# A change to a kernel

A Trainium2 kernel in raw Bass. Each change is traced through the code before it is run; then its result is given, and at the end why.

## The inputs

From the reference program:

~~~python
D_MODEL = 1024
BATCH = 1
SEQ = 256
DEPTH = 2
GRID_W = 64
CTX_LEN = 256
Q_BLOCK = 128
ROPE_BASE = 10000.0
EPS = 1e-6
MLA_HEADS = 8
MLA_NOPE = 64
MLA_ROPE = 32
MLA_QK = MLA_NOPE + MLA_ROPE
MLA_V = 64
MLA_Q_RANK = 384
MLA_KV_RANK = 256
GQA_HEADS = 8
GQA_KV_HEADS = 2
GQA_GROUP = GQA_HEADS // GQA_KV_HEADS
GQA_DIM = 64
FOUR_GROUPS = 4
FOUR_GROUP_DIM = 128
FOUR_WIDTH = FOUR_GROUPS * FOUR_GROUP_DIM
D_FF = 2816
CONV_W = 3
N_BRANCH = 3
KV_COLS = MLA_KV_RANK + MLA_ROPE + 2 * GQA_KV_HEADS * GQA_DIM
Q_COLS = MLA_Q_RANK + GQA_HEADS * GQA_DIM
FOUR_START = KV_COLS + Q_COLS
GATE_START = FOUR_START + FOUR_WIDTH
IN_COLS = GATE_START + N_BRANCH * D_MODEL
A_HEADS = 8
A_HEAD_DIM = 64
A_WIDTH = A_HEADS * A_HEAD_DIM
DILATED_PATTERNS = ((128, 1), (512, 4), (2048, 16))
A_HALF_STEPS = 64
A_BLOCK = 64
REL_BUCKETS = 32
REL_MAX_DISTANCE = 1024
B_HEADS = 4
B_KEY_DIM = 128
B_VAL_DIM = 256
B_K_WIDTH = B_HEADS * B_KEY_DIM
B_V_WIDTH = B_HEADS * B_VAL_DIM
CHUNK = 32
def setup_inputs(seed=0):
    out = dict(first_inputs(seed))
    for name, value in second_inputs(seed + 1).items():
        if name != "x":
            out[name + "_2"] = value
    return out
def setup_inputs(seed=0):
    import zlib
    import numpy as np
    out = dict(_drawn_inputs(seed))
    spreads = {}
    factors = {'ctx': 2.968,
     'b_mod': 3.808,
     'g_norm1': 8.0,
     'g_norm2': 6.056,
     'g_cq': 8.0,
     'g_ckv': 8.0,
     'g_qn_mla': 8.0,
     'g_kn_mla': 8.0,
     'g_qn_gqa': 8.0,
     'g_kn_gqa': 8.0,
     'conv_b': 8.0,
     'gla_gate_up_2': 2.674,
     'gla_gate_bias_2': 7.741,
     'gla_norm_2': 28.764,
     'hgrn_lower_bounds_2': 8.0,
     'hgrn_norm_2': 25.542,
     'rel_bias_2': 8.0}
    for name, (base, spread) in spreads.items():
        noise = np.random.default_rng([zlib.crc32(name.encode()), seed]).standard_normal(out[name].shape)
        drawn = base * np.exp(spread * noise) if base else spread * noise
        out[name] = __import__('jax').numpy.asarray(drawn.astype(out[name].dtype))
    for name, factor in factors.items():
        out[name] = (out[name] * factor).astype(out[name].dtype)
    return out
~~~

## The kernel

This version passes the check below. Parts that the changes do not touch are left out, as marked.

~~~python
from contextlib import ExitStack
import concourse.bass as bass
import numpy as np
from concourse import mybir
F32 = mybir.dt.float32
F32R = mybir.dt.float32r
U32 = mybir.dt.uint32
ALU = mybir.AluOpType
ACT = mybir.ActivationFunctionType
AX = mybir.AxisListType
P = 128
D = 1024
# ... lines 13 to 53 left out
MERGE_ROWS = 18
SLOT = MERGE_ROWS * P
COLS = 256
CHUNK8 = KD * COLS
# ... lines 58 to 75 left out
class Units:
# ... lines 77 to 87 left out
    def made_now(self):
        return self.made if self.loop is None else self.loop[0] * self.loop[1] + self.made
    def reads_now(self, b, back=0):
        n = self.reads[b] - back
        return n if self.loop is None or not self.loop[2][b] else self.loop[0] * self.loop[2][b] + n
# ... lines 93 to 103 left out
class Tally:
# ... lines 105 to 109 left out
    def now(self, back=0):
        n = self.n - back
        return n if self.loop is None else self.loop[0] * self.loop[1] + n
# ... lines 113 to 147 left out
def two_block_kernel(nc, a, out):
    ctx = ExitStack()
    with ctx:
# ... lines 151 to 165 left out
        eps = sb("eps", [P, 4])
# ... lines 167 to 271 left out
        x_loaded, ctx_loaded, loaded = sem("x_loaded"), sem("ctx_loaded"), sem("loaded")
# ... lines 273 to 277 left out
        dve_done, act_done = sem("dve_done"), sem("act_done")
# ... lines 279 to 283 left out
        zeros_ready, gains_ready, tables_ready, gqa_ready = sem("zeros_ready"), sem("gains_ready"), sem("tables_ready"), sem("gqa_ready")
        roots_ready, xn_ready = sem("roots_ready"), sem("xn_ready")
# ... lines 286 to 309 left out
        def _(pe):
            u = Units()
            ring = Ring(landed)
            fine = Tally(fine_ready)
# ... lines 314 to 322 left out
            def split_weights(k, n, loads=1):
                ring.next(loads)
                p = fine.n % PAIRS
                pe.wait_ge(fine_ready, fine.next())
                slot_release.append(("fine", fine.n))
                return [w[:, p, 0:k * n].rearrange("p (k n) -> p k n", k=k) for w in (w_co, w_fi)]
            def begin():
                b = u.bank()
                if u.loop is not None or u.reads[b] > 1:
# ... lines 332 to 336 left out
            def evacuated(reads=None):
                for b in range(GEMM_BANKS):
                    if u.reads[b]:
                        pe.wait_ge(bank_read[b], u.reads_now(b) if reads is None else reads[b])
            def seen_next(s, by=1):
                pe.wait_ge(s, seen[s].next(by))
            def enter_loop(i, units, events, loads, split):
                u.enter(i, units, events)
                ring.enter(i, loads)
                fine.enter(i, len(loads) if split else 0)
            def leave_loop(times):
# ... lines 348 to 350 left out
                for turn in range(1, times):
                    slot_release.extend([(kind, v + turn * (n if kind == "fine" else events)) for kind, v in body])
                for c in (u, ring, fine):
# ... lines 354 to 360 left out
            def three(o, stationary, moving, first, last):
                (sc, sf), (mc, mf) = stationary, moving
                nc.tensor.matmul(o, sc, mc, start=first, stop=False)
# ... lines 364 to 371 left out
            def token_rows(o, acts, a0, t, w, k_rows, n, first, last):
                for k in range(k_rows):
                    mm = three(o, [v[:, a0 + k, t * P:(t + 1) * P] for v in acts], [v[:, k, 0:n] for v in w],
                               first and k == 0, last and k == k_rows - 1)
# ... lines 376 to 403 left out
            def mod_product(w=None):
                own = w is None
# ... lines 406 to 440 left out
            def norm(nt, project=False, started=0):
                for t in range(nt):
# ... lines 443 to 449 left out
                if project:
                    seen_next(h_ready)
                    token_product(hT, nt - 1, w, COLS)
                else:
                    pe.wait_ge(h_ready, seen[h_ready].next(nt))
# ... lines 455 to 597 left out
            def merge(l):
# ... lines 599 to 607 left out
                with pe.Fori(0, KD // 2) as i:
                    enter_loop(i, 12, 14, [3, 4, 3, 4], True)
                    for _ in range(2):
                        first = split_weights(MERGE_ROWS, P, 3)
                        for b in range(2):
                            gate([(first, 8 * b + k) for k in range(KD)])
                        second = split_weights(MERGE_ROWS, P, 4)
                        gate([(first, 16), (first, 17)] + [(second, k) for k in range(6)])
                        for b in range(3):
                            ps = begin()
                            for k in range(4):
# ... lines 619 to 622 left out
                                mm = three(o, [v[:, 6 + 4 * b + k, :] for v in second], acts, k == 0, k == 3)
# ... lines 624 to 643 left out
            def ffn_down(l):
                nt = items_of(l)
                made = seen[m_done].n
                parts_n = len(DOWN_ROWS)
                with pe.Fori(0, D // WIDE) as i:
                    enter_loop(i, nt, parts_n - 1 + nt, [1] * parts_n, True)
                    k0, accs = 0, []
                    for part, rows in enumerate(DOWN_ROWS):
                        w = split_weights(rows, WIDE)
                        pe.wait_ge(m_done, made + k0 + rows)
                        for t in range(nt):
# ... lines 655 to 698 left out
            def turn_x(*updates):
                for t in range(2):
                    pe.wait_ge(x_done, updates[t])
# ... lines 702 to 860 left out
        def _(act):
# ... lines 862 to 864 left out
            done = Tally(act_done)
            seen = {s: Tally(s) for s in (x_done, h_ready, raw_ready, ssh_ready, max_done, pT_done, mid_ready, lng_ready,
                                          f_ready, d_ready, scan_read, ln_root, y_ready)}
            sent = {s: Tally(s) for s in (exp_done, pT_copied)}
            act.dma_start(sheets[0:KD, C_SHEET, :], a["c"][0].rearrange("(k p) -> k p", p=P)).then_inc(first_loaded, 16)
            act.dma_start(sheets[KD:2 * KD, C_SHEET, :], a["c_ctx"].rearrange("(k p) -> k p", p=P)).then_inc(first_loaded, 16)
            act.dma_start(ident[:, :], a["c_ident"]).then_inc(first_loaded, 16)
            act.dma_start(x_tok[:, 0:2, :], a["x"][0].rearrange("(t p) d -> p t d", p=P)).then_inc(x_loaded, 16)
            def take():
                b = u.bank()
                act.wait_ge(gemm_done, u.event())
                return b, pb[b]
            def skip(n=1):
                for _ in range(n):
                    u.bank()
                    u.event()
            def read(ins, b):
                ins.then_inc(bank_read[b], 1)
            def step(ins):
                ins.then_inc(act_done, 1)
                done.next()
            def settle():
                act.wait_ge(act_done, done.now())
            def evacuated():
                for b in range(GEMM_BANKS):
                    if u.reads[b]:
                        act.wait_ge(bank_read[b], u.reads_now(b))
            def seen_next(s, by=1):
                act.wait_ge(s, seen[s].next(by))
            def copy_out(dst, m=P, n=512):
                b, ps = take()
                read(nc.scalar.copy(dst, ps[0:m, 0:n]), b)
            def split(size, loads=1, ahead=0):
                s, v = ring.next(loads)
                act.wait_ge(landed[s], v)
                act.wait_ge(gemm_done, u.made_now() + ahead)
                p = coarse.n % PAIRS
                nc.scalar.copy(w_co[:, p, 0:size], raw_w[:, s, 0:size]).then_inc(coarse_ready, 1)
                coarse.next()
            def coarse_of(dst):
                b, ps = take()
                n = dst.shape[1] * dst.shape[2]
                nc.scalar.copy(dst, ps[:, 0:n].rearrange("p (k t) -> p k t", k=dst.shape[1])).then_inc(act_coarse, 1)
            mod_chunks = [0]
            def mod_chunk(last=False):
                if mod_chunks[0]:
                    skip()
                if not last:
                    ring.next()
                    skip()
                    mod_chunks[0] += 1
            def sqrt_table():
                step(nc.scalar.activation(small[:, 94:95], eps[:, 0:1], ACT.Sqrt))
            def squares_of_x(tiles, updates=None):
                for t in tiles:
                    if updates:
                        act.wait_ge(x_done, updates - len(tiles) + t + 1)
                    step(nc.scalar.activation(squares[:, t * D:(t + 1) * D], x_tok[:, t, :], ACT.Square, accum_out=small[:, t:t + 1]))
            def roots_of_x(t0, t1):
                nc.scalar.activation(small[:, 4 + t0:4 + t1], small[:, t0:t1], ACT.Sqrt, scale=1.0 / D,
                                     bias=eps[:, 0:1]).then_inc(roots_ready, 1)
            def norm(l, second, nt, updates):
# ... lines 927 to 936 stand in the diff
                    if t >= 2:
                        act.wait_ge(h_ready, before + t - 1)
                    b, ps = take()
                    for k in range(4):
                        m = nc.scalar.activation(affine[:, t % 2, k, :], ps[:, k * P:(k + 1) * P], ACT.Identity,
                                                 scale=mod_gain[:, l, second, k, t // 2:t // 2 + 1],
                                                 bias=mod_t[:, l, 3 * KD * second + k, t // 2:t // 2 + 1])
                        if k < 3:
                            step(m)
                    read(m, b)
                    act.wait_ge(bank_read[b], u.reads_now(b))
                    settle()
                    nc.scalar.copy(hT[0][:, 0:4, t * P:(t + 1) * P], affine[:, t % 2, 0:4, :]).then_inc(h_coarse, 1)
                    if l == second == 0 and t < 2:
                        act.wait_ge(ctx_loaded, 16)
                        squares_of_x([t + 2])
                        settle()
                        roots_of_x(t + 2, t + 3)
                    skip()
                    if t == l == second == 0:
                        skip(2)
                    if not second:
                        if t == nt - 1:
                            split(CHUNK8)
                        if t >= 1:
                            copy_out(proj[:, t - 1, 0:COLS], n=COLS)
                if not second:
                    copy_out(proj[:, nt - 1, 0:COLS], n=COLS)
                seen[h_ready].next(nt)
            def project(l):
                for c in range(COLS, AT_TAIL, WIDE):
                    split(CHUNK8)
                    u.event()
                    split(CHUNK8 if c + WIDE < AT_TAIL else KD * (AT_GATE - AT_TAIL))
                    if c == LATENTS_DONE:
                        latent_roots(l)
                    for t, m in wide_tiles(l, c):
                        if t % 2 == 0:
                            copy_out(proj[:, t, c:c + m], n=m)
                        else:
                            skip()
                for t in range(items_of(l)):
                    if t % 2 == 0:
                        copy_out(proj[:, t, AT_TAIL:AT_GATE], n=AT_GATE - AT_TAIL)
                    else:
                        skip()
            def latent_roots(l):
                full = items_of(l)
                sqrt_table()
                evacuated()
                for t in range(4):
                    step(nc.scalar.activation(lat_squares[:, t * KV_RANK:(t + 1) * KV_RANK], proj[:, t, AT_CKV:AT_CKV + KV_RANK],
                                              ACT.Square, accum_out=small[:, 16 + t:17 + t]))
                    if t < full:
                        at = 4 * KV_RANK + t * Q_RANK
                        step(nc.scalar.activation(lat_squares[:, at:at + Q_RANK], proj[:, t, AT_CQ:AT_CQ + Q_RANK], ACT.Square,
                                                  accum_out=small[:, 20 + t:21 + t]))
                settle()
                nc.scalar.activation(small[:, 24:28], small[:, 16:20], ACT.Sqrt, scale=1.0 / KV_RANK,
                                     bias=eps[:, 0:1]).then_inc(roots_ready, 1)
                nc.scalar.activation(small[:, 28:28 + full], small[:, 20:20 + full], ACT.Sqrt, scale=1.0 / Q_RANK,
                                     bias=eps[:, 0:1]).then_inc(roots_ready, 1)
            def gain_columns():
                act.wait_ge(gains_ready, 1)
# ... lines 1001 to 1009 left out
                settle()
# ... lines 1011 to 1022 left out
            def heads_prep(l):
# ... lines 1024 to 1043 left out
                def squares_of(s):
                    kind, t = tiles[s]
                    settle()
# ... lines 1047 to 1106 left out
            def heads_loop(heads, p_sb, pT_sb, keys_of, s_in, fill, fills, after, scaled=False):
                made = []
                for i in range(heads + 2):
                    if i < heads:
# ... lines 1111 to 1115 left out
                        src = pb[4 + J % 2][:, 0:nk] if s_in is None else s_in[:, J % 2, 0:nk]
# ... lines 1117 to 1142 left out
            def merge(l):
                n = items_of(l) * P
                act.wait_ge(gates_saved, 16)
                with act.Fori(0, KD // 2) as i:
# ... lines 1147 to 1149 left out
                    for f in range(2):
                        split(SLOT, 4)
                        for br in range(3):
                            if br == 2:
                                u.event()
                                split(SLOT, 3)
                            b, ps = take()
                            b1 = (u.turn - 4) % GEMM_BANKS
                            act.wait_ge(bank_read[b1], u.reads_now(b1))
                            read(nc.scalar.activation(sg[:, br, 0:n], ps[:, 0:n], ACT.Sigmoid), b)
                        skip(3)
                    for c in (u, ring, coarse):
                        c.leave(KD // 2)
            def mix_out(l):
                for c in range(D // WIDE):
                    split(CHUNK8)
                    u.event()
                    split(CHUNK8)
                    skip(items_of(l))
            def ffn_up(l):
                ns = items_of(l) // 2
                n = items_of(l) * P
                def middle(acc, j, c):
                    b, ps = take()
                    nc.scalar.activation(acc[:, j, 0:n], ps[:, 0:n], ACT.Identity,
                                         scale=cols[:, 2 * l, bass.ds(c + T_TAP1, 1)],
                                         bias=cols[:, 2 * l + 1, bass.ds(c + T_CONVB, 1)]).then_inc(conv_mid, 1)
                    return b, u.reads_now(b)
                def pair(f, used):
                    split(CHUNK8)
                    act.wait_ge(mid_ready, used)
                    taps = [middle(conv_a, j, f + j) for j in range(2)]
                    split(CHUNK8)
                    for j, (b, v) in enumerate(taps):
                        act.wait_ge(bank_read[b], v)
                        nc.scalar.activation(conv_a[:, j, 0:n], conv_a[:, j, 0:n], ACT.Silu).then_inc(silu_done, 1)
                    for j in range(2):
                        middle(conv_v, j, f + j + KF)
                times = D_FF // COLS // 2
                m0 = seen[mid_ready].n
                with act.Fori(0, times) as i:
                    u.enter(i, 8, 8)
                    ring.enter(i, [1] * 4)
                    coarse.enter(i, 4)
                    for p in range(2):
                        pair(i * 4 + 2 * p, i * 4 + (m0 + 2 * p))
                    for c in (u, ring, coarse):
                        c.leave(times)
                pair(times * 4, m0 + times * 4)
                seen[mid_ready].next(KF)
            def ffn_down(l):
                nt = items_of(l)
                parts_n = len(DOWN_ROWS)
                with act.Fori(0, D // WIDE) as i:
                    u.enter(i, nt, parts_n - 1 + nt)
                    ring.enter(i, [1] * parts_n)
                    coarse.enter(i, parts_n)
                    for part in range(parts_n):
                        split(AFTER_DOWN[part])
                        if part < parts_n - 1:
                            u.event()
                    skip(nt)
                    for c in (u, ring, coarse):
                        c.leave(D // WIDE)
            seen[mid_ready].next()
            copy_out(cols[:, C_SHEET, 0:2 * KD], n=2 * KD)
            evacuated()
            nc.scalar.activation(sil_c[:, :, :], cols[:, C_SHEET, 0:2 * KD].rearrange("p (s k) -> p k s", s=2),
# ... lines 1218 to 1227 stand in the diff
                norm(l, 0, 4, updates)
                project(l)
                act.wait_ge(diff_saved, 16)
                latents(l)
                heads_prep(l)
                attend(l)
                if l == 0:
                    mod_chunk(last=True)
                    skip()
                split(SLOT, 3)
                fourier(l)
                merge(l)
                mix_out(l)
                updates += D // WIDE * items_of(l)
                norm(l, 1, items_of(l), updates)
                ffn_up(l)
                ffn_down(l)
                updates += D // WIDE * items_of(l)
                seen[y_ready].next(KD)
            def turn_x():
                for t in range(2):
                    for half in range(2):
                        coarse_of(xT[0][:, 4 * half:4 * half + 4, t * P:(t + 1) * P])
            def features_out(func, dst, scale=1.0):
                for j in range(2):
                    b, ps = take()
                    read(nc.scalar.activation(dst(j), ps[:, 0:SEQ], func, scale=scale), b)
            def features(func, dst, scale=1.0, following=CHUNK8):
                split(following)
                features_out(func, dst, scale)
            def tokens_out(dst):
                for t in range(2):
                    copy_out(dst[:, t, :], n=COLS)
            def tokens(dst):
                split(CHUNK8)
                tokens_out(dst)
            def scan_scores(d):
                skip()
                b, ps = take()
                read(nc.scalar.copy(sT[:, 1, d * GROUP:(d + 1) * GROUP, :],
                                    ps[:, 0:GROUP * P].rearrange("p (h t) -> p h t", h=GROUP)), b)
            exps = [0]
            def exponentials(d, unit):
                run, mid, last, inv = decay[d][0:4]
                seen_next(d_ready, 3)
                n = 5 * exps[0]
                exps[0] += 1
                nc.scalar.activation(inv, mid, ACT.Exp, scale=-unit).then_inc(exps_ready, 1)
                nc.scalar.activation(last, last, ACT.Exp, scale=unit).then_inc(exps_ready, 1)
                nc.scalar.activation(spans[d], totals[d], ACT.Exp, scale=unit).then_inc(exps_ready, 1)
                act.wait_ge(exps_ready, n + 1)
                nc.scalar.activation(mid, mid, ACT.Exp, scale=unit).then_inc(exps_ready, 1)
                act.wait_ge(exps_ready, n + 3)
                nc.scalar.activation(run, run, ACT.Exp, scale=unit).then_inc(exps_ready, 1)
            def scan_norm(banks, scale):
                seen_next(scan_read)
                act.wait_ge(y_ready, seen[y_ready].n)
                for j, ps in enumerate(banks):
                    step(nc.scalar.activation(osb[:, j * 512:(j + 1) * 512], ps[:, :], ACT.Copy, scale=scale))
                for j, ps in enumerate(banks):
                    m = nc.scalar.activation(osq[:, j * 512:(j + 1) * 512], ps[:, :], ACT.Square, scale=scale)
                    if j < len(banks) - 1:
# ... lines 1290 to 1299 left out
            def out_tail(following):
                split(CHUNK8)
                u.event()
                split(CHUNK8)
                u.event()
                split(CHUNK8)
                for _ in range(2):
                    u.event()
                if following:
                    split(following)
# ... lines 1310 to 1315 left out
            split(CHUNK8)
# ... lines 1317 to 1323 left out
            for d in range(2):
# ... lines 1325 to 1329 left out
                settle()
                step(nc.scalar.activation(zt, zt, ACT.Exp, scale=-1.0))
                settle()
# ... lines 1333 to 1347 left out
            split(CHUNK8)
# ... lines 1349 to 1352 left out
            for grp in range(2):
                for d in range(2):
# ... lines 1355 to 1359 left out
                    elif d == 0:
                        split(CHUNK8)
                        u.event()
                if grp == 1:
                    scan_root(B_VAL)
                    split(CHUNK8)
# ... lines 1366 to 1393 left out
            for g in range(C_GROUPS):
# ... lines 1395 to 1397 left out
                if more:
                    split(CHUNK8)
                    split(CHUNK8, ahead=2)
# ... lines 1401 to 1403 left out
                else:
                    split(CHUNK8)
                    u.event()
                if more:
                    split(CHUNK8, ahead=2)
                scan_norm([pb[6 + g % 2]], C_DIM ** -0.5)
                if not more:
                    rest_taken()
                    split(CHUNK8)
# ... lines 1413 to 1422 left out
        def _(dve):
# ... lines 1424 to 1443 left out
            def settle():
                dve.wait_ge(dve_done, done.now())
            def link(ins):
                step(ins)
                settle()
# ... lines 1449 to 1457 left out
            def fine(size):
                s, p = slots[0] % RING, coarse.n % PAIRS
                slots[0] += 1
                dve.wait_ge(coarse_ready, coarse.next())
                nc.vector.tensor_tensor(w_fi[:, p, 0:size], raw_w[:, s, 0:size], w_co[:, p, 0:size].bitcast(F32),
                                        ALU.subtract).then_inc(fine_ready, 1)
            def fine_of(acts, k0, k, t0, t):
                b, ps = take()
                seen_next(act_coarse)
                read(nc.vector.tensor_tensor(acts[1][:, k0:k0 + k, t0:t0 + t],
                                             ps[:, 0:k * t].rearrange("p (k t) -> p k t", k=k),
                                             acts[0][:, k0:k0 + k, t0:t0 + t].bitcast(F32), ALU.subtract), b)
            def split_here(parts, src):
                link(nc.vector.tensor_copy(parts[0], src))
                return nc.vector.tensor_tensor(parts[1], src, parts[0].bitcast(F32), ALU.subtract)
            def later():
                b = u.bank()
                return b, u.event(), u.reads_now(b)
            def made(unit):
                dve.wait_ge(gemm_done, unit[1])
                return unit[0], pb[unit[0]]
            def mod_out(unit, l, c, n):
                b, ps = made(unit)
                at = slice(2 * c, 2 * (c + n))
                bias = cols[:, 5, l * MOD_TILES + 2 * c:l * MOD_TILES + 2 * (c + n)]
                bias = bias.rearrange("p (m s) -> p m s", s=1).to_broadcast([P, 2 * n, 2])
                strips = ps[:, 0:2 * n * P].rearrange("p (m j r) -> p m r j", m=2 * n, j=MOD_STRIPS)[:, :, 0:2, :]
                link(nc.vector.tensor_reduce(mod_t[:, l, at, :], strips, AX.X, ALU.add))
                read(nc.vector.tensor_tensor(mod_t[:, l, at, :], mod_t[:, l, at, :], bias, ALU.add), b)
            filled, noted = [FIRST_MOD], [FIRST_MOD]
            def mod_units(last=False):
                units = [later()] if noted[0] > FIRST_MOD else []
                noted[0] += 1
                return units if last else units + [later()]
            def mod_chunk(units=None, last=False):
                units = units or mod_units(last)
                if filled[0] > FIRST_MOD:
                    mod_out(units[0], *divmod(filled[0] - 1, MOD_CHUNKS), 1)
                if not last:
                    slots[0] += 1
                    filled[0] += 1
                    b, ps = made(units[-1])
                    read(nc.vector.tensor_copy(mod_row, ps[0:MOD_ROWS, 0:COLS]), b)
            def gains(l, second):
                sec, g = (4, T_G2) if second else (1, T_G1)
                gain = cols[:, 2 * l, g:g + KD].rearrange("p (k s) -> p k s", s=1).to_broadcast([P, KD, 2])
                return nc.vector.scalar_tensor_tensor(out=mod_gain[:, l, second, :, :], in0=mod_t[:, l, sec * KD:(sec + 1) * KD, :],
                                                      scalar=1.0, in1=gain, op0=ALU.add, op1=ALU.mult)
            def xn_of(t):
                nc.vector.tensor_scalar(xn[:, t % 2, :], x_tok[:, t, :], small[:, 8 + t:9 + t], None, ALU.mult).then_inc(xn_ready, 1)
            def norm_begin(t0, t1):
                seen_next(roots_ready)
                link(nc.vector.reciprocal(small[:, 8 + t0:8 + t1], small[:, 4 + t0:4 + t1]))
            def norm(l, second, nt, first=None):
                used = []
                if first is None:
                    norm_begin(0, nt)
                for t in range(nt):
                    if t >= 2:
                        dve.wait_ge(gemm_done, used[t - 2])
                        if first is not None:
                            norm_begin(t, t + 1)
                    if t >= 2 or first is None:
# ... lines 1521 to 1528 stand in the diff
                    skip()
            def norm_out(l, t, second, used, unit=None):
                if unit is None:
                    skip()
                    unit = later()
                b, ps = made(unit)
                reads = unit[2]
                used.append(unit[1])
                if t >= 1 and not second:
                    skip()
                for k in range(4, 8):
                    m = nc.vector.tensor_scalar(affine[:, t % 2, k, :], ps[:, (k - 4) * P:(k - 3) * P],
                                                mod_gain[:, l, second, k, t // 2:t // 2 + 1],
                                                mod_t[:, l, 3 * KD * second + k, t // 2:t // 2 + 1], ALU.mult, ALU.add)
                    if k < 7:
                        step(m)
                read(m, b)
                dve.wait_ge(bank_read[b], reads)
                settle()
                at = slice(t * P, (t + 1) * P)
                link(nc.vector.tensor_copy(hT[0][:, 4:8, at], affine[:, t % 2, 4:8, :]))
                seen_next(h_coarse)
                nc.vector.tensor_tensor(hT[1][:, :, at], affine[:, t % 2, :, :], hT[0][:, :, at].bitcast(F32),
                                        ALU.subtract).then_inc(h_ready, 1)
            def project(l):
                for c in range(COLS, AT_TAIL, WIDE):
                    fine(CHUNK8)
                    u.event()
                    fine(CHUNK8 if c + WIDE < AT_TAIL else KD * (AT_GATE - AT_TAIL))
                    if c == LATENTS_DONE:
                        latent_begin(l)
                    for t, m in wide_tiles(l, c):
                        if t % 2 == 1:
                            copy_out(proj[:, t, c:c + m], n=m)
                        else:
                            skip()
                for t in range(items_of(l)):
                    if t % 2 == 1:
                        copy_out(proj[:, t, AT_TAIL:AT_GATE], n=AT_GATE - AT_TAIL)
                    else:
                        skip()
            def latent_begin(l):
                full = items_of(l)
                evacuated()
                seen_next(roots_ready, 2)
                step(nc.vector.reciprocal(small[:, 56:60], small[:, 24:28]))
                link(nc.vector.reciprocal(small[:, 60:60 + full], small[:, 28:28 + full]))
                for t in range(2):
                    latent_rows(l, t)
            def latent_rows(l, t):
                m = nc.vector.tensor_scalar(lat_n[:, t % 2, 0:KV_RANK], proj[:, t, AT_CKV:AT_CKV + KV_RANK],
                                            small[:, 56 + t:57 + t], None, ALU.mult)
                if t < items_of(l):
                    step(m)
                    m = nc.vector.tensor_scalar(lat_n[:, t % 2, KV_RANK:KV_RANK + Q_RANK], proj[:, t, AT_CQ:AT_CQ + Q_RANK],
                                                small[:, 60 + t:61 + t], None, ALU.mult)
                m.then_inc(xn_ready, 1)
            def latents(l):
                full = items_of(l)
                used = []
                def turned(t):
# ... lines 1590 to 1608 left out
            def heads_prep(l):
# ... lines 1610 to 1621 left out
                def rotate(dst, src, table, heads, half):
# ... lines 1623 to 1626 left out
                    settle()
# ... lines 1628 to 1633 left out
                def rotate_gqa(s):
# ... lines 1635 to 1644 left out
                    settle()
# ... lines 1646 to 1653 left out
                if l == 0:
                    dve.wait_ge(gains_ready, 1)
# ... lines 1656 to 1702 left out
                settle()
# ... lines 1704 to 1710 left out
            def heads_loop(heads, keys_of, dst, bias, fill, fills, after, scaled=False):
                for i in range(heads + 3):
                    if i < heads:
# ... lines 1714 to 1717 left out
                        if bias is not None:
# ... lines 1719 to 1748 left out
            def merge(l):
                n = items_of(l) * P
                with dve.Fori(0, KD // 2) as i:
# ... lines 1752 to 1754 left out
                    for f in range(2):
                        fine(SLOT)
# ... lines 1757 to 1762 left out
                        fine(SLOT)
# ... lines 1764 to 1784 left out
            def mix_out(l):
                for c in range(D // WIDE):
                    fine(CHUNK8)
                    u.event()
                    fine(CHUNK8)
# ... lines 1790 to 1794 left out
            def ffn_up(l):
# ... lines 1796 to 1800 left out
                    u_s = ps[:, 0:n].rearrange("p (s t) -> p s t", s=ns)
                    a_s = acc[:, j, 0:n].rearrange("p (s t) -> p s t", s=ns)
                    link(nc.vector.scalar_tensor_tensor(out=a_s[:, :, 1:SEQ], in0=u_s[:, :, 0:SEQ - 1],
                                                        scalar=cols[:, 2 * l, bass.ds(f + T_TAP0, 1)],
                                                        in1=a_s[:, :, 1:SEQ], op0=ALU.mult, op1=ALU.add))
                    read(nc.vector.scalar_tensor_tensor(out=a_s[:, :, 0:SEQ - 1], in0=u_s[:, :, 1:SEQ],
                                                        scalar=cols[:, 2 * l + 1, bass.ds(f + T_TAP2, 1)],
                                                        in1=a_s[:, :, 0:SEQ - 1], op0=ALU.mult, op1=ALU.add), b)
                    return b
                def pair(f):
                    fine(CHUNK8)
                    for j in range(2):
                        taps(f + j, conv_a, j)
                    fine(CHUNK8)
                    for j in range(2):
                        b = taps(f + j + KF, conv_v, j)
                        dve.wait_ge(bank_read[b], u.reads_now(b))
                        seen_next(silu_done)
                        nc.vector.tensor_tensor(mT[:, bass.ds(f + j, 1), 0:n], conv_a[:, j, 0:n], conv_v[:, j, 0:n],
                                                ALU.mult).then_inc(mid_ready, 1)
                times = D_FF // COLS // 2
                with dve.Fori(0, times) as i:
                    counts = (u, done, coarse, seen[conv_mid], seen[silu_done])
                    u.enter(i, 8, 8)
                    done.enter(i, 8)
                    coarse.enter(i, 4)
                    seen[conv_mid].enter(i, 8)
                    seen[silu_done].enter(i, 4)
                    for p in range(2):
                        pair(i * 4 + 2 * p)
                    for c in counts:
                        c.leave(times)
                slots[0] += 4 * (times - 1)
                pair(times * 4)
            def ffn_down(l):
                nt = items_of(l)
                parts_n = len(DOWN_ROWS)
                with dve.Fori(0, D // WIDE) as i:
                    u.enter(i, nt, parts_n - 1 + nt)
                    coarse.enter(i, parts_n)
                    for part in range(parts_n):
                        fine(AFTER_DOWN[part])
                        if part < parts_n - 1:
                            u.event()
                    dve.wait_ge(gates_loaded, 16 * GATE_LOADS[2 * l + 1])
                    for t in range(nt):
                        b, ps = take()
                        add_to_x(1, t, i * WIDE, t // 2, b, ps, t)
                    for c in (u, coarse):
                        c.leave(D // WIDE)
                n_x[0] += (D // WIDE - 1) * nt
                slots[0] += parts_n * (D // WIDE - 1)
            for b in range(GEMM_BANKS):
                nc.vector.memset(pb[b][:, 0:COLS], 0.0).then_inc(banks_cleared, 1)
            for j, e in enumerate((EPS, MLA_QK * EPS, GQA_DIM * EPS, LN_EPS)):
                step(nc.vector.memset(eps[:, j:j + 1], e))
            nc.vector.memset(small[:, 95:96], 0.0).then_inc(mid_ready, 1)
            nc.vector.memset(gain_cols[:, :, :], 1.0).then_inc(gains_ready, 1)
            skip()
            def first_row(c):
                if c < RING:
                    slots[0] += 1
# ... lines 1863 to 1868 stand in the diff
            b, ps = take()
            read(nc.vector.tensor_tensor(diff_sb, ps[0:HEADS, 0:DIFFS], lncount_sb, ALU.add), b)
            dve.wait_ge(bank_read[b], u.reads_now(b))
# ... lines 1872 to 1882 stand in the diff
            first_unit = later()
            first_row(7)
            mod_out(later(), 0, 6, 2)
            settle()
            dve.wait_ge(bank_read[(u.turn - 1) % GEMM_BANKS], u.reads_now((u.turn - 1) % GEMM_BANKS))
            gains(0, 0).then_inc(mod_ready, 1)
            dve.wait_ge(mod_ready, 1)
            for l in range(DEPTH):
                norm(l, 0, 4, None if l else first_unit)
                project(l)
                latents(l)
                if l == 0:
                    dve.wait_ge(diff_saved, 16)
                heads_prep(l)
                attend(l)
                if l == 0:
                    mod_chunk(last=True)
                    copy_out(gate_rows, 2 * KD)
                    evacuated()
                    for layer, second in ((0, 1), (1, 0)):
                        step(gains(layer, second))
                    gains(1, 1).then_inc(mod_ready, 1)
                fine(SLOT)
                fourier(l)
                merge(l)
                mix_out(l)
                dve.wait_ge(x_done, n_x[0])
                norm(l, 1, items_of(l))
                ffn_up(l)
                ffn_down(l)
                dve.wait_ge(x_done, n_x[0])
            assert n_x[0] == X_UPDATES
            nc.vector.memset(up_sb, 0.0).then_inc(up_cleared, 1)
            step(nc.vector.memset(ones, 1.0))
            link(nc.vector.memset(resets, 1.0))
            step(nc.vector.memset(resets.rearrange("p (c t) -> p c t", t=CHUNK)[:, :, 0:1], 0.0))
            def turn_x():
                for t in range(2):
                    for half in range(2):
                        fine_of(xT, 4 * half, 4, t * P, P)
            def chunk(following=CHUNK8, units=2):
                fine(following)
                skip(units)
            scans = [0]
            def decays(d, g):
                run, mid, last = decay[d][0:3]
                scans[0] += 1
                if d == 0:
                    link(nc.vector.tensor_tensor_scan(run, resets, g, 0.0, ALU.mult, ALU.add))
                else:
                    link(nc.vector.tensor_tensor_scan(run[:, ::-1], resets, g[:, ::-1], 0.0, ALU.mult, ALU.add))
                rv, mv, lv = [v.rearrange("p (c t) -> p c t", t=CHUNK) for v in (run, mid, last)]
                ref, end = (CHUNK // 2 - 1, CHUNK - 1) if d == 0 else (CHUNK // 2, 0)
                shape = [P, GROUP * CHUNKS, CHUNK]
                nc.vector.tensor_tensor(lv, rv[:, :, end:end + 1].to_broadcast(shape), rv, ALU.subtract).then_inc(d_ready, 1)
                nc.vector.tensor_tensor(mv, rv, rv[:, :, ref:ref + 1].to_broadcast(shape), ALU.subtract).then_inc(d_ready, 1)
                total = rv[:, :, end].rearrange("p (h c) -> p h c", h=GROUP)
                near, far = [totals[d][:, k, :].rearrange("p (h c) -> p h c", h=GROUP) for k in range(2)]
                settle()
                step(nc.vector.tensor_tensor(far[:, :, 1:7:5], total[:, :, 2:6:3], total[:, :, 3:5], ALU.add))
                step(nc.vector.tensor_copy(far[:, :, 2:6:3], total[:, :, 3:5]))
                step(nc.vector.tensor_copy(near[:, :, 0:8:4], total[:, :, 1:6:4]))
                step(nc.vector.tensor_copy(near[:, :, 3:8:4], total[:, :, 2:7:4]))
                settle()
                nc.vector.tensor_tensor(far[:, :, 0:8:7], far[:, :, 1:7:5], total[:, :, 1:7:5], ALU.add).then_inc(d_ready, 1)
            def factors(d, scan, q, k):
# ... lines 1949 to 1957 left out
                for src, half in ((last, d), (run, 1 - d)):
                    seen_next(kd_ready if src is last else qd_ready)
# ... lines 1960 to 1962 left out
                    if src is last:
                        step(m)
                m.then_inc(span2_ready, 1)
                for src, t in ((last, d), (run, 1 - d)):
# ... lines 1967 to 1969 left out
                    if src is last:
# ... lines 1971 to 1988 left out
            def scan_norm(V, f0, gain0, gates):
# ... lines 1990 to 1995 left out
                settle()
# ... lines 1997 to 2000 left out
                settle()
# ... lines 2002 to 2013 left out
            def out_tail(l, norm, rest, following):
                fine(CHUNK8)
# ... lines 2016 to 2018 left out
                fine(CHUNK8)
                fine(CHUNK8)
# ... lines 2021 to 2025 left out
                for t in range(2):
# ... lines 2027 to 2031 left out
                    if t and following:
                        fine(following)
                    settle()
# ... lines 2035 to 2070 left out
            settle()
# ... lines 2072 to 2087 left out
            settle()
            for scan in range(4):
# ... lines 2090 to 2099 left out
                elif d == 0:
                    fine(CHUNK8)
# ... lines 2102 to 2104 left out
            fine(CHUNK8)
# ... lines 2106 to 2113 left out
            def forget(g):
                c = c_in[g % 2]
                evacuated()
                for d in range(2):
# ... lines 2118 to 2121 left out
                    settle()
# ... lines 2123 to 2142 left out
            for g in range(C_GROUPS):
# ... lines 2144 to 2146 left out
                if more:
                    c_decays(g + 1, 0)
                    fine(CHUNK8)
                    c_decays(g + 1, 1)
                    skip(2)
                    fine(CHUNK8)
                    evacuated()
                    c_factors(g + 1, 0)
                    fine(CHUNK8)
# ... lines 2156 to 2158 left out
                else:
                    fine(CHUNK8)
                    u.event()
                    rest = rest_taken()
                    fine(CHUNK8)
                    root = roots()
                if gates:
                    fine(CHUNK8)
# ... lines 2167 to 2175 left out
        def _(pool):
# ... lines 2177 to 2206 left out
            updates = 0
            heads = 0
            for l in range(DEPTH):
                if l:
                    pool.wait_ge(x_done, updates)
# ... lines 2212 to 2248 left out
                updates += D // WIDE * items_of(l)
                pool.wait_ge(x_done, updates)
# ... lines 2251 to 2255 left out
                def fine(f):
                    nc.gpsimd.tensor_tensor(mid(mT_parts[1], f), mid(mT, f), mid(mT_parts[0], f).bitcast(F32),
                                            ALU.subtract).then_inc(m_done, 1)
                pool.wait_ge(mid_ready, made + 2)
                coarse(0)
                with pool.Fori(0, KF - 1) as i:
# ... lines 2262 to 2264 left out
                    fine(i)
                pool.wait_ge(mid_coarse, made + KF)
                fine(KF - 1)
                gates(1)
                updates += D // WIDE * items_of(l)
            pool.wait_ge(x_done, updates)
# ... lines 2271 to 2282 left out
            pool.wait_ge(x_done, updates + 2)
            norm_rows(1)
            for t in range(2):
                pool.wait_ge(x_done, updates + 3 + t)
# ... lines 2287 to 2289 left out
        def _(sp):
            n = [0]
            kinds = {"mm": gemm_done, "fine": fine_ready}
# ... lines 2293 to 2304 left out
            def stream(times, slots, pieces_of):
                first = n[0]
                for j in range(slots):
                    load(pieces_of(0, j))
                per = slot_release[first + slots][1] - slot_release[first][1]
                with sp.Fori(1, times) as i:
                    for j in range(slots):
                        kind, v = slot_release[first + slots + j - RING]
                        sp.wait_ge(kinds[kind], i * per + (v - per))
                        fill((first + j) % RING, pieces_of(i, j))
# ... lines 2315 to 2431 left out
~~~

## The check

Each version is built for the chip and then run in the instruction-level simulator with its race detector on. The run must end, and the outputs must be finite and agree with the reference within bounds. A version can fail by a data race, a semaphore race, a deadlock, NaN or inf, wrong values, a read of memory that it has not written, or a refusal by the build. The simulator fills memory that was never written with NaN and refuses most reads of bytes that still belong to an earlier tile. The race detector takes semaphore waits and drains, with what follows from them, as order. Queue order serves between TensorE's matmuls and transposes, except in the row-tile case below; on another engine it does not order a compute instruction's write after an earlier compute instruction's read, whatever the distance. It also counts as data races, when nothing orders them, two engines on one PSUM bank and 32-partition quadrant, reads included; two matmuls from different row tiles of one tiling mode into one bank and quadrant; and two Pool instructions in which different Q7 cores both read or both write the same 16 partitions, the cores being counted from each operand's start partition. A wait on an engine's compute instruction covers its earlier compute instructions. Most reads of SBUF or PSUM bytes last written under another tensor's name are refused, padding included.

## Change 1, to the kernel above

~~~diff
--- before.py
+++ after.py
@@ -927,10 +927,8 @@
                 if updates:
                     sqrt_table()
                     squares_of_x(range(nt), updates)
-                settle()
-                roots_of_x(0, nt if updates else 2)
-                if l == second == 0:
-                    split(CHUNK8)
+                    settle()
+                    roots_of_x(0, nt)
                 act.wait_ge(mod_ready, 1 if l == second == 0 else 2)
                 before = seen[h_ready].n
                 for t in range(nt):
@@ -1218,10 +1216,13 @@
                                  ACT.Silu).then_inc(silu_ready, 1)
             act.wait_ge(x_loaded, 16)
             squares_of_x(range(2))
+            settle()
+            roots_of_x(0, 2)
             skip(5)
             [ring.next() for _ in range(RING)]
             for s in range(C_SHEET):
                 copy_out(cols[:, s, 0:SHEET_ROWS[s]], n=SHEET_ROWS[s])
+            split(CHUNK8)
             skip(6)
             updates = 0
             for l in range(DEPTH):
@@ -1521,8 +1522,6 @@
                         xn_of(t)
                     if t >= 1:
                         norm_out(l, t - 1, second, used, first if t == 1 else None)
-                        if t == 1 and first is not None:
-                            fine(CHUNK8)
                 norm_out(l, nt - 1, second, used)
                 if not second:
                     fine(CHUNK8)
@@ -1863,6 +1862,11 @@
                 copy_out(first_rows[:, c * COLS:(c + 1) * COLS], MOD_ROWS, COLS)
             for c in range(5):
                 first_row(c)
+                if c == 1:
+                    dve.wait_ge(x_loaded, 16)
+                    norm_begin(0, 2)
+                    xn_of(0)
+                    xn_of(1)
             skip(C_SHEET)
             evacuated()
             dve.wait_ge(loaded, 16 * OTHER_LOADS)
@@ -1872,11 +1876,8 @@
             nc.vector.memset(small[:, 95:96], 0.0).then_inc(diff_ready, 1)
             mod_out(later(), 0, 0, 2)
             mod_out(later(), 0, 2, 2)
-            dve.wait_ge(x_loaded, 16)
-            norm_begin(0, 2)
-            xn_of(0)
-            xn_of(1)
             first_row(5)
+            fine(CHUNK8)
             first_row(6)
             mod_out(later(), 0, 4, 2)
             skip()
~~~

### Trace

1. The diff, hunk by hunk.
 - ACT `norm`: `settle()` and `roots_of_x(0, nt)` now run only under `if updates:`. The `split(CHUNK8)` for `l == second == 0` is removed. Touches `small`, `eps`, `act_done`, `roots_ready`, `w_co`, `coarse_ready`.
 - ACT prologue: `settle()` and `roots_of_x(0, 2)` now follow `squares_of_x(range(2))`. `split(CHUNK8)` now sits after the sheet copies, before `skip(6)`.
 - DVE `norm`: `fine(CHUNK8)` at `t == 1` is removed.
 - DVE prologue: the `x_loaded` wait, `norm_begin(0, 2)`, `xn_of(0)` and `xn_of(1)` move into the first-row loop at `c == 1`.
 - DVE later: those four lines leave their old place, and `fine(CHUNK8)` is placed after `first_row(5)`.

2. Counts in ACT `norm`. At l=0, second=0, `updates` is 0, so `norm` issues no roots for tiles 0 and 1; the prologue issues them once. For the other norms, `updates` is non-zero and `roots_of_x(0, nt)` still runs. DVE waits `roots_ready` through `seen_next`: value 1 at `c == 1`, then `norm_begin(2, 3)` and `norm_begin(3, 4)` for 2 and 3. ACT increments in that order: prologue, then `roots_of_x(t + 2, t + 3)` at t=0 and t=1. The counts agree.

3. Can DVE hang at `c == 1`? It waits for `x_loaded` 16 and `roots_ready` 1. ACT reaches the roots after `copy_out(cols[:, C_SHEET, 0:2 * KD])` (the first unit), `evacuated()` on its own read, the Silu, `x_loaded`, two squares and `settle()`. On the printed lines ACT waits there for nothing that DVE does after `c == 1`. No cycle shows. DVE's reciprocal reads `small[:, 4:6]` after that wait, `link` settles it, and `xn_of` then reads `small[:, 8:10]`.

4. Units around the moved split. ACT: 1 sheet, `skip(5)`, `C_SHEET` copies, then `split`, then `skip(6)`. DVE after its `skip(C_SHEET)`: diff, mod 0, mod 2, row 5, row 6, mod 4, which are ACT's six skips. The split's wait `act.wait_ge(gemm_done, u.made_now() + ahead)` is therefore six units weaker than before. Is something in `w_co[:, 0]` still read by those six units? `coarse.n` is 0, so p = 0 and no earlier split has filled that pair. Whether the first mod chunks are stored there is in lines left out, so no finding rests on it.

5. The ring slot for the moved `fine`. ACT takes `RING` slots, then the split takes number `RING`. DVE uses `slots[0] % RING` after `first_row(0..5)`, each adding one only `if c < RING`. Both match if RING is at most 6. `merge` takes 4 slots per trip and indexes the ring statically in a `Fori`, which calls for RING to divide 4. So `slots[0]` has reached RING before `fine`, and both name the same slot. The definition of RING is left out, but this loop shape fits only small values.

6. Does `fine` stall DVE for ever? It waits for `coarse_ready` 1. ACT gives that after the landing, and after `gemm_done` reaches the last sheet unit. DVE has already issued the reads of rows 0 to 4 by then, and ACT has itself copied the sheets out. The load needs a ring slot that an early mod chunk releases. On the printed lines there is no dependence on `first_row(6)` or anything later. ACT increments `coarse_ready` after its own `landed` wait, so DVE's read of `raw_w` is ordered too.

7. Operands of the moved roots. `roots_of_x(0, 2)` is `nc.scalar.activation(small[:, 4:6], small[:, 0:2], ACT.Sqrt, scale=1.0 / D, bias=eps[:, 0:1])`. `small[:, 0:2]` comes from the two `accum_out` squares, and `settle()` waits for them. Who writes `eps[:, 0:1]`? DVE does: `step(nc.vector.memset(eps[:, j:j + 1], e))`, incrementing `dve_done`. This is issued after `nc.vector.memset(pb[b][:, 0:COLS], 0.0).then_inc(banks_cleared, 1)` for every GEMM bank. The Trainium skill's overview says engines run in parallel, each on its own stream, and meet only through semaphores. Which wait on ACT covers this write?

8. Every ACT wait before the new roots, from the printed lines: `gemm_done` for the first unit (in `take`), `bank_read` for ACT's own copy (in `evacuated`), `x_loaded` 16 (filled by ACT's own DMA), and `act_done` in `settle()`. `seen[mid_ready].next()` only advances a Tally; it issues no wait. None of these is a DVE semaphore.

9. Could the order come through PE? The first unit turns the C_SHEET sheet. Its inputs arrive under `first_loaded`, and its bank is fresh, so no earlier `bank_read` of DVE's is needed. If PE waits for `banks_cleared` first, that covers the bank memsets and what precedes them on DVE. The eps memsets stand after the bank memsets, so they are not covered. PE's own opening lines are left out; an order would need a PE wait on a DVE increment at or after the eps memset, such as `mid_ready` or `gains_ready`. No printed line shows one.

10. Why the old place was ordered: the roots ran after all the sheet copies. Those units come after five rows that DVE evacuates with `read(...)`, and PE's `begin` waits for `bank_read` before reusing a bank. DVE's first-row reads follow the eps memsets in its queue, and a wait on an engine's compute instruction covers its earlier compute instructions. Thus eps → DVE read of a row → PE reuse → `gemm_done` → ACT copy → roots. The new place stands before `skip(5)` and the sheet copies, so this chain is cut.

11. Is the result also wrong? The eps memsets are short and early, while ACT first waits for DMAs and a PE unit, so in time the value is very probably there. The detector asks for semaphore order, though, and finds a DVE write and an ACT read of `eps[:, 0]` without one.

12. Remaining places. `sqrt_table()` also reads eps, but it first runs in `latent_roots`, long after the copies. `xn_of` writes both `xn` halves earlier; their allocation is left out, so any alias stays undecided. The `xn_ready` increments keep their order, two before the tiles at t ≥ 2. The bitcast and operand forms are unchanged.

13. Weighing. Counts, ring slots and waits for the moved split hold on the printed lines. The moved `roots_of_x(0, 2)` lost the transitive order that protected its `eps` bias, and nothing printed replaces it. The forecast is a data race on `eps` between DVE's memset and ACT's Sqrt. The doubt is a hidden PE wait before its first unit.

Verdict before the run: it fails with a data race (chance of passing: 33 in 100).

### Result

The version failed with a data race.

~~~text
RaceCondition: Single-core race (core 0)
READ(eps) without proper synchronization with prior op WRITE(eps) which is DVE instruction #5, but this READ is only synchronized with DVE instructions through #4.
Prior Instruction I-11946 : DVE Memset out=[dt.float32@eps_set:[[4, 128], [1, 1]]] mode=Const constant=897988541  update:S[dve_done]++1
Current Instruction I-9242 : ACT Activation wait:S[act_done]>=2 out=[dt.float32@small_set+4:[[96, 128], [1, 2]]] in=[dt.float32@small_set:[[96, 128], [1, 2]], dt.float32@eps_set:[[4, 128], [1, 1]], 0.0009765625, 0] func=ActivationFunctionType.Sqrt  update:S[roots_ready]++1
~~~

## Trying a fix

Steps 7 to 10 found this fault. DVE #5 is the first `eps` memset; the Sqrt's own wait, `act_done` at 2, covers ACT's squares, and its order reaches only DVE #4. The `mid_ready` memset follows all four `eps` memsets; ACT counts it without waiting.

~~~diff
--- before.py
+++ after.py
@@ -1210,5 +1210,5 @@
                     for c in (u, ring, coarse):
                         c.leave(D // WIDE)
-            seen[mid_ready].next()
+            seen_next(mid_ready)
             copy_out(cols[:, C_SHEET, 0:2 * KD], n=2 * KD)
             evacuated()
~~~

A wait for `mid_ready` at 1 covers DVE's earlier `eps` memsets, so the early Sqrt is ordered after its bias. The Tally advances by one as before. Later increments in `ffn_up` follow ACT's `silu_done`, hence this wait, and the printed DVE prologue waits for nothing before that memset. The remaining doubt is the early `xn` and `w_co` writes, whose aliases and readers are left out. Chance of passing: 76 in 100.

The patched version passed the check.

The pass confirms that a `mid_ready` wait orders the `eps` write before the early Sqrt; the patched version was not run on a chip. The patch cures the fault and keeps the change whole. Standing before the first `copy_out`, it also holds that copy, the Silu and the squares behind DVE's `eps` memsets; the same wait directly before `roots_of_x(0, 2)` would leave them free of it. The pass clears the forecast's doubt over `xn` and `w_co` only as far as the check sees.

## Why change 1 failed

The check's rule decides the case: a read on one engine needs order from waits or drains after a write on another, and a wait on an engine's compute instruction covers that engine's earlier compute instructions. Before the change the Sqrt stood in `norm`, behind the sheet copies. Their units likely reuse banks that DVE's first-row reads release, though PE's wait is in a partly unprinted `begin`.

A chip can be harmed: the Trainium skill's big-picture page says engines run in parallel and unsynchronised concurrent access is a real hazard. The memset stands early in DVE's queue, but no semaphore ensures that it has ended before the moved Sqrt reads its bias.

The trace in hindsight. Steps 7 to 9 decided the case and hold. The run settles the doubt about a hidden PE wait: none reached the `eps` write. Step 9 rested on PE's left-out opening lines, step 10 on the partly unprinted body of `begin`, and step 5's ring size on an inference about RING; step 4 left the use of `w_co` open. The patched version keeps the moved `split` and `fine`, so the check found no fault in them.

To carry over. When an instruction is moved earlier on its engine, list every operand, constant tiles such as a bias included, and find a wait or drain still ahead of it that covers each writer, directly or through other engines' waits, and for its output the earlier readers too; a chain through bank reuse can be lost by the move.
